# Mean over the last axis of a 32 × 512 × 1024 tensor

A Trainium2 kernel in Tile, and a series of changes to it. Each change is traced through the code, then its result is given.

The 16384 rows are spread over 128 partitions, and each partition holds 15 first, 97 main and 16 last rows that the SP queue loads into three `bulk` slots and some single tiles. The DVE sums most rows with `reduce_sum` or `dve_mean`, ACT sums others with an accumulating Copy whose output goes to `junk` in PSUM, and Pool scales `res0` and `res`. The last row arrives as two halves, `pa` and `pb`, and the final `dve_mean` writes its mean into `fin`. Generated semaphores order the body. At finalize, `close_while_storing` moves the store of `fin` into the end block and counts the completion of the final `dve_mean` and of that store on the semaphore `landed`.

## The reference

~~~python
import numpy as np
def setup_inputs():
    batch, seq, dim = 32, 512, 1024
    return {
        "x": np.random.randn(batch, seq, dim).astype(np.float32),
        "divisor": float(dim),
    }
def reference(x: np.ndarray, divisor: float) -> np.ndarray:
    return (np.sum(x, axis=-1) / divisor).astype(np.float32)
import numpy as _np_drawn
_drawn = setup_inputs
def setup_inputs():
    _np_drawn.random.seed(247205658)
    return _drawn()
~~~

## The kernel

This version passes the check below.

~~~python
import copy
import dataclasses
from contextlib import ExitStack
import concourse.bass as bass
import concourse.tile as tile
from concourse import bass_utils, mybir
from concourse._compat import with_exitstack
F32 = mybir.dt.float32
ADD = mybir.AluOpType.add
COPY = mybir.ActivationFunctionType.Copy
AX = mybir.AxisListType.X
SP = mybir.EngineType.SP
DVE = mybir.EngineType.DVE
POOL = mybir.EngineType.Pool
def start_loads_at_once(nc):
    first, body = nc.main_func.blocks[0], nc.main_func.blocks[1]
    loads = []
    for i in body.instructions:
        if i.engine == SP:
            if type(i).__name__ != "InstDMACopy" or (i.sync_info and i.sync_info.on_wait):
                break
            loads.append(i)
    names = {i.name for i in loads}
    assert names
    body.instructions = [i for i in body.instructions if i.name not in names]
    at = next(
        k for k, i in enumerate(first.instructions) if i.engine == SP and type(i).__name__ == "InstDrain"
    )
    first.instructions = first.instructions[:at] + loads + first.instructions[at:]
def with_sync(i, on_wait=None, on_update=None):
    s = i.sync_info or mybir.SyncInfo(on_wait=(), on_update=())
    return copy.replace(
        i,
        sync_info=mybir.SyncInfo(
            on_wait=s.on_wait if on_wait is None else on_wait,
            on_update=s.on_update if on_update is None else on_update,
        ),
    )
def latest_wait_first(nc):
    def rank(i, w):
        own = {"DVE": "DVE_", "Activation": "Activation_", "SP": "DVE_", "Pool": "DVE_"}
        if w.ant_name.startswith("DMAHW") and i.engine != SP:
            return 0
        return 1 if w.ant_name.startswith(own.get(str(i.engine).split(".")[-1], "?")) else 2
    for block in nc.main_func.blocks[1:2]:
        block.instructions = [
            with_sync(i, on_wait=tuple(sorted(i.sync_info.on_wait, key=lambda w: rank(i, w))))
            if i.sync_info and len(i.sync_info.on_wait) > 1
            else i
            for i in block.instructions
        ]
def close_while_storing(nc, landed):
    body, end = nc.main_func.blocks[1], nc.main_func.blocks[-1]
    own = dict(sync_type="semaphore", id=landed.num, ant_name=landed.name)
    def update(mode, value):
        return (mybir.SyncUpdate(update_mode=mode, update_value=value, **own),)
    store = [i for i in body.instructions if i.engine == SP and type(i).__name__ == "InstDMACopy"][-1]
    (lane,) = store.sync_info.on_update
    (done,) = [w for w in store.sync_info.on_wait if w.ant_name.startswith("DVE_")]
    others = tuple(w for w in store.sync_info.on_wait if w.id != done.id)
    result = [i for i in body.instructions if i.engine == DVE and i.sync_info and i.sync_info.on_update][-1]
    (count,) = result.sync_info.on_update
    assert (count.id, count.update_mode, count.update_value) == (done.id, "sem-inc", 1)
    drain, *rest = end.instructions
    assert drain.engine == SP and type(drain).__name__ == "InstDrain"
    needs = {w.id: w for w in drain.sync_info.on_wait}
    assert needs[lane.id].wait_value > lane.update_value
    needs[lane.id] = dataclasses.replace(
        needs[lane.id], wait_value=needs[lane.id].wait_value - lane.update_value
    )
    assert needs[done.id].wait_value == done.wait_value
    needs[done.id] = dataclasses.replace(done, wait_value=done.wait_value - 1)
    def first(engine, among):
        i = next(i for i in among if i.engine == engine)
        assert type(i).__name__ == "InstDrain"
        return i
    enter, gather = first(SP, rest), first(POOL, rest)
    last = nc.sync.wait_ge(landed, 17).ins
    assert nc.main_func.blocks[-1].instructions[-1].name == last.name
    body.instructions = [
        with_sync(i, on_update=update("sem-inc", 1)) if i.name == result.name else i
        for i in body.instructions
        if i.name != store.name
    ]
    issued = dataclasses.replace(done, id=landed.num, ant_name=landed.name, wait_value=1)
    end.instructions = [
        with_sync(drain, on_wait=others),
        enter,
        with_sync(store, on_wait=(issued,), on_update=update("sem-add-imm", 16)),
        *(
            with_sync(i, on_wait=tuple(needs.values())) if i.name == gather.name else i
            for i in rest
            if i.name not in (enter.name, last.name)
        ),
        with_sync(last, on_update=update("sem-sub-imm", 17)),
    ]
@with_exitstack
def kernel_body(
    ctx: ExitStack,
    tc: tile.TileContext,
    x: bass.AP,
    divisor: float,
    out: bass.AP,
):
    nc = tc.nc
    landed = nc.alloc_semaphore("landed")
    nc.at_finalize(start_loads_at_once)
    nc.at_finalize(latest_wait_first)
    nc.at_finalize(lambda nc: close_while_storing(nc, landed))
    xf = x.flatten_outer_dims()
    N, D = xf.shape
    P = nc.NUM_PARTITIONS
    scale = 1.0 / float(divisor)
    J = N // P
    assert J * P == N
    F, L = 15, 16
    M = J - F - L
    W = M + L
    x_first = bass.AP(tensor=x.tensor, offset=0, ap=[[F * D, P], [D, F], [1, D]])
    x_main = bass.AP(tensor=x.tensor, offset=P * F * D, ap=[[W * D, P], [D, M], [1, D]])
    x_last = bass.AP(tensor=x.tensor, offset=P * F * D + M * D, ap=[[W * D, P], [D, L], [1, D]])
    o_first = bass.AP(tensor=out.tensor, offset=0, ap=[[F, P], [1, F]])
    o_main = bass.AP(tensor=out.tensor, offset=P * F, ap=[[W, P], [1, M]])
    o_last = bass.AP(tensor=out.tensor, offset=P * F + M, ap=[[W, P], [1, L]])
    first = [(2, 0), (13, 0)]
    main = [(14, 0)] * 5 + [(14, 4), (13, 5)]
    last = [(9, 4), (4, 2), (2, 1)]
    assert sum(n for n, _ in first) == F
    assert sum(n for n, _ in main) == M and sum(n for n, _ in last) == L - 1
    pad = ctx.enter_context(tc.tile_pool(name="pad", bufs=1))
    pad.tile([P, 224], F32, name="pad")
    bulk = ctx.enter_context(tc.tile_pool(name="bulk", bufs=3))
    one = ctx.enter_context(tc.tile_pool(name="one", bufs=1))
    psum = ctx.enter_context(tc.tile_pool(name="junk", bufs=4, space=bass.MemoryType.PSUM))
    c = 512
    t4 = one.tile([P, 4, D], F32, name="t4")
    t2 = one.tile([P, 2, D], F32, name="t2")
    pa = one.tile([P, 768], F32, name="pa")[:, :c]
    pb = one.tile([P, D - c + 16], F32, name="pb")[:, : D - c + 2]
    res0 = one.tile([P, F], F32, name="res0")
    res = one.tile([P, M], F32, name="res")
    fin = one.tile([P, L], F32, name="fin")
    nc.gpsimd.memset(pb[:, D - c :], 0.0)
    def load(dst, src):
        tc.keep_in_program_order(nc.sync.dma_start(out=dst, in_=src))
    def act_sum(dst, src, by=1.0):
        junk = psum.tile([P, D], F32, name="junk")
        nc.scalar.activation(junk, src, COPY, scale=by, accum_out=dst)
    def dve_mean(dst, src, by=scale):
        h = src.shape[-1] // 2
        nc.vector.tensor_tensor_reduce(
            out=src[:, :h], in0=src[:, :h], in1=src[:, h:], scale=by, scalar=0.0,
            op0=ADD, op1=ADD, accum_out=dst,
        )
    for loads, src, dst in ((first, x_first, res0), (main, x_main, res)):
        j = 0
        for rows, on_act in loads:
            t = bulk.tile([P, 14, D], F32, name="t")
            load(t[:, :rows, :], src[:, j : j + rows, :])
            d = rows - on_act
            for i in range(d, rows):
                act_sum(dst[:, j + i : j + i + 1], t[:, i, :])
            nc.vector.reduce_sum(out=dst[:, j : j + d], in_=t[:, :d, :], axis=AX)
            j += rows
        nc.gpsimd.tensor_scalar_mul(out=dst, in0=dst, scalar1=scale)
    j = 0
    for rows, on_act in last:
        t = bulk.tile([P, 14, D], F32, name="t")[:, :rows, :] if rows > 4 else t4 if rows == 4 else t2
        load(t, x_last[:, j : j + rows, :])
        d = rows - on_act
        for i in range(rows):
            if i < d:
                dve_mean(fin[:, j + i : j + i + 1], t[:, i, :])
            else:
                act_sum(fin[:, j + i : j + i + 1], t[:, i, :], by=scale)
        j += rows
    load(pa, x_last[:, j, :c])
    load(pb[:, : D - c], x_last[:, j, c:])
    tc.keep_in_program_order(nc.sync.dma_start(out=o_first, in_=res0))
    tc.keep_in_program_order(nc.sync.dma_start(out=o_main, in_=res))
    dve_mean(pb[:, D - c : D - c + 1], pa, by=1.0)
    dve_mean(fin[:, j:], pb)
    tc.keep_in_program_order(nc.sync.dma_start(out=o_last, in_=fin))
_INS = ['x', 'divisor']
_OUTS = [((32, 512), 'float32')]
_NUMBERS = {'divisor': 1024.0}
def kernel(**inputs):
    import numpy as _np
    import concourse.bacc as _bacc
    import concourse.tile as _tile
    from concourse import mybir as _mybir
    from concourse.bass_utils import run_bass_kernel_spmd as _run
    nc = _bacc.Bacc("TRN2", target_bir_lowering=False, num_devices=1)
    arrays, args = {}, []
    for name in _INS:
        if name in _NUMBERS:
            args.append(_NUMBERS[name])
            continue
        a = _np.ascontiguousarray(inputs[name])
        if a.dtype.kind in "iu":
            a = a.astype(_np.int64)
        arrays[f"in_{name}_dram"] = a
        args.append(nc.dram_tensor(f"in_{name}_dram", a.shape, _mybir.dt.from_np(a.dtype), kind="ExternalInput").ap())
    for i, (shape, dtype) in enumerate(_OUTS):
        dt = _mybir.dt.from_np(_np.dtype(dtype))
        args.append(nc.dram_tensor(f"out_{i}_dram", shape, dt, kind="ExternalOutput").ap())
    with _tile.TileContext(nc) as tc:
        kernel_body(tc, *args)
    r = _run(nc, [arrays], core_ids=[0])
    got = tuple(r.results[0][f"out_{i}_dram"] for i in range(len(_OUTS)))
    return got[0]
~~~

## The check

Each version is built for the chip and then run in the instruction-level simulator with its race detector on. The run must end, and the outputs must be finite and agree with the reference within bounds. A version can fail by a data race (a PSUM bank conflict among them), a semaphore race, a deadlock, NaN or inf, wrong values, a read of memory that it has not written, or a refusal by the build. The simulator fills memory that was never written with NaN and refuses most reads of bytes that still belong to an earlier tile. Tile gives a tile its slot at its first write; tiles of one tag take their slots in the order in which the code first writes them, while other ready work may be reordered; a deadlock over slots is found when the kernel is built.

## Change 1, to the kernel above

~~~diff
--- before.py
+++ after.py
@@ -12,6 +12,7 @@
 SP = mybir.EngineType.SP
 DVE = mybir.EngineType.DVE
 POOL = mybir.EngineType.Pool
+ACT = mybir.EngineType.Activation
 def start_loads_at_once(nc):
     first, body = nc.main_func.blocks[0], nc.main_func.blocks[1]
     loads = []
@@ -54,10 +55,9 @@
     own = dict(sync_type="semaphore", id=landed.num, ant_name=landed.name)
     def update(mode, value):
         return (mybir.SyncUpdate(update_mode=mode, update_value=value, **own),)
-    store = [i for i in body.instructions if i.engine == SP and type(i).__name__ == "InstDMACopy"][-1]
+    (store,) = [i for i in body.instructions if i.engine == ACT and type(i).__name__ == "InstDMACopy"]
     (lane,) = store.sync_info.on_update
     (done,) = [w for w in store.sync_info.on_wait if w.ant_name.startswith("DVE_")]
-    others = tuple(w for w in store.sync_info.on_wait if w.id != done.id)
     result = [i for i in body.instructions if i.engine == DVE and i.sync_info and i.sync_info.on_update][-1]
     (count,) = result.sync_info.on_update
     assert (count.id, count.update_mode, count.update_value) == (done.id, "sem-inc", 1)
@@ -70,29 +70,36 @@
     )
     assert needs[done.id].wait_value == done.wait_value
     needs[done.id] = dataclasses.replace(done, wait_value=done.wait_value - 1)
-    def first(engine, among):
-        i = next(i for i in among if i.engine == engine)
-        assert type(i).__name__ == "InstDrain"
-        return i
-    enter, gather = first(SP, rest), first(POOL, rest)
-    last = nc.sync.wait_ge(landed, 17).ins
+    last = nc.sync.wait_ge(landed, 18).ins
     assert nc.main_func.blocks[-1].instructions[-1].name == last.name
+    (clear,) = [i for i in rest if getattr(i, "op_name", "") == "EVENT_SEMAPHORE_RANGE_CLEAR"]
     body.instructions = [
         with_sync(i, on_update=update("sem-inc", 1)) if i.name == result.name else i
         for i in body.instructions
         if i.name != store.name
     ]
-    issued = dataclasses.replace(done, id=landed.num, ant_name=landed.name, wait_value=1)
+    issued = dataclasses.replace(done, id=landed.num, ant_name=landed.name, wait_value=2)
+    stores = {
+        u.id
+        for i in body.instructions
+        if i.engine == SP and type(i).__name__ == "InstDMACopy" and "out_" in str(i.outs[0])
+        for u in i.sync_info.on_update
+    }
+    before = [w for w in needs.values() if w.id not in stores]
+    after = [w for w in needs.values() if w.id in stores]
+    others = tuple(w for w in store.sync_info.on_wait if w.id != done.id)
+    own_done = with_sync(nc.scalar.wait_ge(landed, 1).ins, on_wait=others, on_update=update("sem-inc", 1))
+    issued_too = nc.sync.wait_ge(landed, 2).ins
+    waits = [nc.sync.wait_ge(landed, 1).ins for _ in range(len(before) + len(after))]
+    waits = [with_sync(i, on_wait=(w,), on_update=()) for i, w in zip(waits, before + after)]
     end.instructions = [
-        with_sync(drain, on_wait=others),
-        enter,
+        *waits[: len(before)],
+        own_done,
         with_sync(store, on_wait=(issued,), on_update=update("sem-add-imm", 16)),
-        *(
-            with_sync(i, on_wait=tuple(needs.values())) if i.name == gather.name else i
-            for i in rest
-            if i.name not in (enter.name, last.name)
-        ),
-        with_sync(last, on_update=update("sem-sub-imm", 17)),
+        issued_too,
+        *waits[len(before) :],
+        copy.replace(clear, engine=SP),
+        with_sync(last, on_update=update("sem-sub-imm", 18)),
     ]
 @with_exitstack
 def kernel_body(
@@ -180,7 +187,7 @@
     tc.keep_in_program_order(nc.sync.dma_start(out=o_main, in_=res))
     dve_mean(pb[:, D - c : D - c + 1], pa, by=1.0)
     dve_mean(fin[:, j:], pb)
-    tc.keep_in_program_order(nc.sync.dma_start(out=o_last, in_=fin))
+    tc.keep_in_program_order(nc.scalar.dma_start(out=o_last, in_=fin))
 _INS = ['x', 'divisor']
 _OUTS = [((32, 512), 'float32')]
 _NUMBERS = {'divisor': 1024.0}
~~~

The final store of `fin` moves to the Activation queue, and the end block is rebuilt so that SP alone runs the closing waits and the semaphore clear, with `landed` counting to 18. Two things are to be checked: whether `own_done` and `issued` order every write of `fin` before the store, and whether the moved `clear` runs only after every wait and update on the semaphores it clears.

ACT writes seven columns of `fin`, 4 + 2 + 1 over `last`, and the DVE writes nine, the final one by `result`. `result` reads the `pb` column that the preceding `dve_mean` writes, so its generated wait on the DVE count covers the DVE work in front of it; on completion it adds 1 to `landed`. `own_done` holds `others`, the store's generated waits except the DVE one, which leaves the ACT count for the seven activations, and then adds 1. The store waits for 2, and only these two increments can make 2, so both writers are done.

`clear` stands on SP behind every entry of `needs`: final counts, less the two updates that moved to `landed`. The late waits that remain are those of `result` and that of `own_done`. Each precedes its own increment, and `issued_too` waits for 2 ahead of `clear`. The store's 16 goes to `landed`, which `last` also counts behind the clear in the kernel above, so the clear does not reach it. 1 + 1 + 16 meets 18, and 18 is subtracted.

Verdict: it passes the check.

Result: the version passed the check.

## Change 2, on top of change 1

~~~diff
--- before.py
+++ after.py
@@ -70,7 +70,7 @@
     )
     assert needs[done.id].wait_value == done.wait_value
     needs[done.id] = dataclasses.replace(done, wait_value=done.wait_value - 1)
-    last = nc.sync.wait_ge(landed, 18).ins
+    last = nc.sync.wait_ge(landed, 17).ins
     assert nc.main_func.blocks[-1].instructions[-1].name == last.name
     (clear,) = [i for i in rest if getattr(i, "op_name", "") == "EVENT_SEMAPHORE_RANGE_CLEAR"]
     body.instructions = [
@@ -78,7 +78,7 @@
         for i in body.instructions
         if i.name != store.name
     ]
-    issued = dataclasses.replace(done, id=landed.num, ant_name=landed.name, wait_value=2)
+    issued = dataclasses.replace(done, id=landed.num, ant_name=landed.name, wait_value=1)
     stores = {
         u.id
         for i in body.instructions
@@ -87,19 +87,16 @@
     }
     before = [w for w in needs.values() if w.id not in stores]
     after = [w for w in needs.values() if w.id in stores]
-    others = tuple(w for w in store.sync_info.on_wait if w.id != done.id)
-    own_done = with_sync(nc.scalar.wait_ge(landed, 1).ins, on_wait=others, on_update=update("sem-inc", 1))
-    issued_too = nc.sync.wait_ge(landed, 2).ins
+    issued_too = nc.sync.wait_ge(landed, 1).ins
     waits = [nc.sync.wait_ge(landed, 1).ins for _ in range(len(before) + len(after))]
     waits = [with_sync(i, on_wait=(w,), on_update=()) for i, w in zip(waits, before + after)]
     end.instructions = [
         *waits[: len(before)],
-        own_done,
         with_sync(store, on_wait=(issued,), on_update=update("sem-add-imm", 16)),
         issued_too,
         *waits[len(before) :],
         copy.replace(clear, engine=SP),
-        with_sync(last, on_update=update("sem-sub-imm", 18)),
+        with_sync(last, on_update=update("sem-sub-imm", 17)),
     ]
 @with_exitstack
 def kernel_body(
~~~

The `own_done` instruction and its `others` waits are removed, so the Activation-queue store waits only for `landed` to reach 1, and the closing count becomes 17. Two things are to be checked: whether every `act_sum` write to `fin` has completed before the store reads it, and whether the remaining updates of `landed` reach the values that `issued_too` and `last` wait for.

ACT runs 16 activations: nine into `res`, then `fin` columns 5 to 8, 11, 12 and 14. The store reads all 16 columns of `fin`, and its only wait is `landed` at 1, an increment made by `result` on the DVE. `result` reads `pb` and writes `fin[:, 15]`, neither touched by ACT, and nothing that the DVE waited for before it covers an activation into `fin`, so it says nothing about those activations.

What is left is ACT's own stream. `junk` has 4 buffers, so the sixteenth activation waits for the twelfth, and the store stands behind that wait. The thirteenth, which writes `fin` column 8, and the three after it are covered by nothing. The Trainium skill's PSUM page states that the sequencer waits only until earlier instructions are dispatched. The ACT count in `before` holds SP, not ACT. The DMA can read column 8 while it is being written.

On `landed`, `result` gives 1, enough for `issued_too`, and the store's 16 makes 17 for `last`. The counts close; the unordered read of `fin` is the fault.

Verdict: it fails with a data race.

Result: the version failed with a data race.

~~~text
RaceCondition: Single-core race (core 0)
READ(fin_74) without proper synchronization with prior op WRITE(fin_74) which is Activation instruction #13, but this READ is only synchronized with Activation instructions through #12. The current op is SDMA packets on HWDGE queue of Activation (qActDynamicHW) engines 0,1,2,3,4,5,6,7,8,9,10,11,12,13,14,15 (#0 on engine 0).
Prior Instruction I-137 : ACT Activation wait:S[Activation_49]>=9 out=[dt.float32@junk_136_set:[[1024, 128], [1, 1024]], dt.float32@fin_74_set+8:[[16, 128], [1, 1]]] in=[dt.float32@t_123_set+8192:[[14336, 128], [1, 1024]], 0, 0.0009765625, 0] func=ActivationFunctionType.Copy  update:S[Activation_49]++1
[cut]
~~~

## Change 3, on top of change 1

~~~diff
--- before.py
+++ after.py
@@ -12,7 +12,6 @@
 SP = mybir.EngineType.SP
 DVE = mybir.EngineType.DVE
 POOL = mybir.EngineType.Pool
-ACT = mybir.EngineType.Activation
 def start_loads_at_once(nc):
     first, body = nc.main_func.blocks[0], nc.main_func.blocks[1]
     loads = []
@@ -55,9 +54,10 @@
     own = dict(sync_type="semaphore", id=landed.num, ant_name=landed.name)
     def update(mode, value):
         return (mybir.SyncUpdate(update_mode=mode, update_value=value, **own),)
-    (store,) = [i for i in body.instructions if i.engine == ACT and type(i).__name__ == "InstDMACopy"]
+    store = [i for i in body.instructions if i.engine == SP and type(i).__name__ == "InstDMACopy"][-1]
     (lane,) = store.sync_info.on_update
     (done,) = [w for w in store.sync_info.on_wait if w.ant_name.startswith("DVE_")]
+    others = tuple(w for w in store.sync_info.on_wait if w.id != done.id)
     result = [i for i in body.instructions if i.engine == DVE and i.sync_info and i.sync_info.on_update][-1]
     (count,) = result.sync_info.on_update
     assert (count.id, count.update_mode, count.update_value) == (done.id, "sem-inc", 1)
@@ -70,7 +70,7 @@
     )
     assert needs[done.id].wait_value == done.wait_value
     needs[done.id] = dataclasses.replace(done, wait_value=done.wait_value - 1)
-    last = nc.sync.wait_ge(landed, 18).ins
+    last = nc.sync.wait_ge(landed, 17).ins
     assert nc.main_func.blocks[-1].instructions[-1].name == last.name
     (clear,) = [i for i in rest if getattr(i, "op_name", "") == "EVENT_SEMAPHORE_RANGE_CLEAR"]
     body.instructions = [
@@ -78,7 +78,7 @@
         for i in body.instructions
         if i.name != store.name
     ]
-    issued = dataclasses.replace(done, id=landed.num, ant_name=landed.name, wait_value=2)
+    issued = dataclasses.replace(done, id=landed.num, ant_name=landed.name, wait_value=1)
     stores = {
         u.id
         for i in body.instructions
@@ -87,19 +87,14 @@
     }
     before = [w for w in needs.values() if w.id not in stores]
     after = [w for w in needs.values() if w.id in stores]
-    others = tuple(w for w in store.sync_info.on_wait if w.id != done.id)
-    own_done = with_sync(nc.scalar.wait_ge(landed, 1).ins, on_wait=others, on_update=update("sem-inc", 1))
-    issued_too = nc.sync.wait_ge(landed, 2).ins
     waits = [nc.sync.wait_ge(landed, 1).ins for _ in range(len(before) + len(after))]
     waits = [with_sync(i, on_wait=(w,), on_update=()) for i, w in zip(waits, before + after)]
     end.instructions = [
         *waits[: len(before)],
-        own_done,
         with_sync(store, on_wait=(issued,), on_update=update("sem-add-imm", 16)),
-        issued_too,
         *waits[len(before) :],
         copy.replace(clear, engine=SP),
-        with_sync(last, on_update=update("sem-sub-imm", 18)),
+        with_sync(last, on_update=update("sem-sub-imm", 17)),
     ]
 @with_exitstack
 def kernel_body(
@@ -187,7 +182,7 @@
     tc.keep_in_program_order(nc.sync.dma_start(out=o_main, in_=res))
     dve_mean(pb[:, D - c : D - c + 1], pa, by=1.0)
     dve_mean(fin[:, j:], pb)
-    tc.keep_in_program_order(nc.scalar.dma_start(out=o_last, in_=fin))
+    tc.keep_in_program_order(nc.sync.dma_start(out=o_last, in_=fin))
 _INS = ['x', 'divisor']
 _OUTS = [((32, 512), 'float32')]
 _NUMBERS = {'divisor': 1024.0}
~~~

The final store of `fin` returns to the SP queue, behind the `before` waits and a wait for `landed` at 1, while `own_done` and `issued_too` go and the count becomes 17. Two things are to be checked: whether `before` and `issued` together cover every write of `fin` that the store reads, and whether `clear` follows every other engine's last use of the semaphores it clears.

`fin` has seven columns from ACT and nine from the DVE. `needs` comes from the closing drain and holds the final ACT count; `stores` holds only the semaphores of the SP output DMAs still in the body, so the ACT count falls in `before`. SP passes it before it reaches the store. The DVE entry in `before` is `done.wait_value - 1`, which covers all DVE work except `result`, and `issued` waits for the 1 that `result` adds to `landed`. All 16 columns are therefore written when the DMA starts.

`clear` comes after `before`, the store and `after`, all on SP. The last uses outside the final counts are the waits of `result`, and they precede the increment of `landed`. The Trainium skill's DMA page says that a DMA's semaphore wait happens on the issuing sequencer. SP itself thus stops at `issued`, and `clear` follows `result`. ACT no longer waits on anything after its activations. The store updates only `landed`: 1 + 16 meets 17, and `last` subtracts 17.

Verdict: it passes the check.

Result: the version passed the check.
